# A change to a kernel

A Trainium2 kernel in Tile. Each change is traced through the code before it is run; then its result is given, and at the end why.

## The inputs

From the reference program:

~~~python
D_MODEL = 2048
BATCH = 1
SEQ = 256
DEPTH = 1
PLE_DIM = 256
D_CONV = D_MODEL // 2
CONV_K = 3
D_REC = D_MODEL // 2
HG_HEAD_DIM = 128
HG_HEADS = D_REC // HG_HEAD_DIM
HG_VDIM = D_REC // HG_HEADS
CHUNK = 64
EPS = 1e-6
LB_FLOOR = 1e-30
IN_SPLITS = [D_CONV, D_CONV, D_CONV, D_CONV,
             D_REC, D_REC, D_REC, D_REC,
             D_MODEL, D_MODEL]
IN_COLS = sum(IN_SPLITS)
kernel_name = "hybrid_shortconv_hgrn2_gated_merge"
_drawn_inputs = setup_inputs
def setup_inputs(seed: int = 0) -> dict:
    key = jax.random.key(seed)
    ks = jax.random.split(key, 16)
    f32 = jnp.float32
    nrm = lambda k, shp: jax.random.normal(k, shp, f32)
    return {
        "x": nrm(ks[0], (BATCH, SEQ, D_MODEL)),
        "p": nrm(ks[1], (DEPTH, BATCH, SEQ, PLE_DIM)),
        "norm_mix_g": 1.0 + 0.02 * nrm(ks[2], (DEPTH, D_MODEL)),
        "w_in": nrm(ks[3], (DEPTH, D_MODEL, IN_COLS)) * D_MODEL ** -0.5,
        "conv_w": nrm(ks[4], (DEPTH, CONV_K, D_CONV)) * CONV_K ** -0.5,
        "lb_param": 0.1 * nrm(ks[5], (DEPTH, D_REC)),
        "hg_norm_g": 1.0 + 0.02 * nrm(ks[6], (DEPTH, D_REC)),
        "w_a_out": nrm(ks[7], (DEPTH, D_CONV, D_MODEL)) * D_CONV ** -0.5,
        "w_b_out": nrm(ks[8], (DEPTH, D_REC, D_MODEL)) * D_REC ** -0.5,
        "w_o": nrm(ks[9], (DEPTH, D_MODEL, D_MODEL)) * D_MODEL ** -0.5,
        "ple_norm_g": 1.0 + 0.02 * nrm(ks[10], (DEPTH, D_MODEL)),
        "w_ple_gate": nrm(ks[11], (DEPTH, D_MODEL, D_MODEL)) * D_MODEL ** -0.5,
        "w_ple_proj": nrm(ks[12], (DEPTH, PLE_DIM, D_MODEL)) * PLE_DIM ** -0.5,
        "final_norm_g": 1.0 + 0.02 * nrm(ks[13], (D_MODEL,)),
    }
def setup_inputs(seed=0):
    import zlib
    import numpy as np
    out = dict(_drawn_inputs(seed))
    spreads = {}
    factors = {'norm_mix_g': 4.066,
     'hg_norm_g': 64.0,
     'ple_norm_g': 64.0,
     'final_norm_g': 7.689,
     'p': 8.0,
     'w_ple_gate': 8.0,
     'w_ple_proj': 8.0}
    for name, (base, spread) in spreads.items():
        noise = np.random.default_rng([zlib.crc32(name.encode()), seed]).standard_normal(out[name].shape)
        drawn = base * np.exp(spread * noise) if base else spread * noise
        out[name] = __import__('jax').numpy.asarray(drawn.astype(out[name].dtype))
    for name, factor in factors.items():
        out[name] = (out[name] * factor).astype(out[name].dtype)
    return out
~~~

## The kernel

This version passes the check below.

~~~python
from contextlib import ExitStack
import numpy as np
import concourse.bass as bass
import concourse.tile as tile
from concourse import mybir
from concourse._compat import with_exitstack
from concourse.masks import make_identity
F32 = mybir.dt.float32
F32R = mybir.dt.float32r
AF = mybir.ActivationFunctionType
ALU = mybir.AluOpType
PSUM = bass.MemoryType.PSUM
P = 128
T = 256
NT = T // P
D = 2048
KT = D // P
DC = 1024
DR = 1024
NH = 8
CW = 512
PLE = 256
EPS = 1e-6
LB_FLOOR = 1e-30
LB_MAX = 1.0 - 1e-6
SCAN = 64
LEVELS = [128, 64, 32, 16, 8, 4, 2]
_FIELD = {"c": 0, "b": 2, "xa": 4, "za": 6, "q": 8, "f": 10, "iv": 12, "og": 14, "ga": 16, "gb": 20}
IN_ORDER = [(n, j) for j in range(2) for n in ("f", "q", "iv", "og", "c", "xa", "za", "b")]
IN_ORDER += [(n, j) for j in range(4) for n in ("ga", "gb")]
PRM_GMIX, PRM_GPLE, PRM_GHG, PRM_LB, PRM_CONV = 0, 16, 32, 40, 48
PRM_N = 72
@with_exitstack
def hybrid_kernel(ctx, tc, xT, x, pT, prm, gfin, masks, w_in, w_a, w_b, w_o, w_pg, w_pp, out):
    nc = tc.nc
    const = ctx.enter_context(tc.tile_pool(name="const", bufs=1))
    wp = ctx.enter_context(tc.tile_pool(name="wp", bufs=1))
    small = ctx.enter_context(tc.tile_pool(name="small", bufs=1))
    ps = ctx.enter_context(tc.tile_pool(name="ps", bufs=1, space=PSUM))
    big = ctx.enter_context(tc.tile_pool(name="big", bufs=1))
    pools, closers = {}, {}
    def open_pool(name, side):
        closers[name] = ExitStack()
        pools[name] = closers[name].enter_context(
            tc.tile_pool(name=name, bufs=1, side=side, reuse_waits="tile")
        )
    def close_pool(name):
        closers.pop(name).close()
        del pools[name]
    open_pool("branch", "right")
    open_pool("tmp1", "right")
    state = {"tmp": "tmp1"}
    uid = [0]
    def nm(s):
        uid[0] += 1
        return f"{s}_{uid[0]}"
    def t4(tag="t4", bufs=None):
        bufs = bufs or {"tmp1": 9, "tmp2": 5, "tmp3": 5}[state["tmp"]]
        return pools[state["tmp"]].tile([P, 1024], F32, tag=tag, bufs=bufs, name=nm(tag))
    def bank(tag):
        return ps.tile([P, CW], F32, tag=tag, bufs=4, name=nm(tag))
    def sc(n, tag="sc", bufs=12):
        return small.tile([P, n], F32, tag=tag, bufs=bufs, name=nm(tag))
    class Weights:
        def __init__(self, dram):
            self.dram = dram
    stream = []
    loaded = {}
    parts = {}
    def load(pos):
        w, g, c = stream[pos]
        nch = w.shape[2]
        key = (id(w), g, c // 2)
        if key not in loaded:
            loaded[key] = wp.tile([P, 2, 2 * CW], F32, tag="raw", bufs=3, name=nm("raw"))
            if nch > 1 and pos >= 4:
                nc.sync.dma_start(out=loaded[key], in_=w[g, :, c : c + 2, :])
        if nch == 1 or pos < 4:
            nc.sync.dma_start(out=loaded[key][:, c % 2, :], in_=w[g, :, c, :])
        return loaded[key]
    def split(pos):
        w, g, c = stream[pos]
        src = load(pos)[:, c % 2, :]
        hi = wp.tile([P, 2 * CW], F32R, tag="whi", bufs=4, name=nm("whi"))
        lo = wp.tile([P, 2 * CW], F32R, tag="wlo", bufs=4, name=nm("wlo"))
        nc.scalar.activation(out=hi, in_=src, func=AF.Copy)
        nc.vector.tensor_tensor(out=lo, in0=src, in1=hi.bitcast(F32), op=ALU.subtract)
        parts[pos] = (hi, lo)
    prm_t = const.tile([P, PRM_N], F32, name="prm_t")
    nc.scalar.dma_start(out=prm_t, in_=prm)
    ident = const.tile([P, P], F32, name="ident")
    make_identity(nc, ident)
    mhalf = const.tile([P, 8], F32, name="mhalf")
    nc.gpsimd.memset(mhalf, -0.5)
    carry = const.tile([P, 1024], F32, name="carry")
    nc.gpsimd.memset(carry, 1.0)
    nc.gpsimd.memset(carry.rearrange("p (n c) -> p n c", c=SCAN)[:, :, 0:1], 0.0)
    mask_t = const.tile([P, len(LEVELS) + 1, P], mybir.dt.int32, name="mask_t")
    def gain(base, k):
        return prm_t[:, base + k : base + k + 1]
    def operand(pool, tag, n):
        return tuple(pool.tile([P, n, T], F32R, tag=tag + x, bufs=1, name=nm(tag + x)) for x in "hl")
    def put(op, k, src, scale=None):
        hi, lo = op[0][:, k, :], op[1][:, k, :]
        if scale is None:
            nc.scalar.activation(out=hi, in_=src, func=AF.Copy)
            nc.vector.tensor_tensor(out=lo, in0=src, in1=hi.bitcast(F32), op=ALU.subtract)
        else:
            nc.scalar.activation(out=hi, in_=src, func=AF.Identity, scale=scale)
            nc.vector.scalar_tensor_tensor(
                out=lo, in0=src, scalar=scale, in1=hi.bitcast(F32), op0=ALU.mult, op1=ALU.subtract
            )
    def rsqrt_of(ss, n, width, tag):
        v = sc(n, tag + "v", 2)
        nc.vector.tensor_scalar(
            out=v, in0=ss, scalar1=1.0 / width, scalar2=EPS, op0=ALU.mult, op1=ALU.add
        )
        r = sc(n, tag + "r", 2)
        nc.gpsimd.tensor_tensor(out=r, in0=v, in1=mhalf[:, :n], op=ALU.pow)
        return r
    def transposed(src, j_of, tag="s"):
        banks = []
        for half in range(2):
            b = bank(tag)
            for i in range(2):
                c = half * 2 + i
                for t in range(NT):
                    nc.tensor.transpose(
                        b[:, i * T + t * P : i * T + (t + 1) * P],
                        src[:, t * CW + c * P : t * CW + (c + 1) * P],
                        ident,
                    )
            banks.append(b)
        return banks
    def scaled(psum, dst):
        for t in range(NT):
            nc.scalar.activation(
                out=dst[:, t * CW : (t + 1) * CW], in_=psum[t], func=AF.Identity,
                scale=state["rstd1"][:, t : t + 1],
            )
    def sig(psum, dst):
        for t in range(NT):
            nc.scalar.activation(
                out=dst[:, t * CW : (t + 1) * CW], in_=psum[t], func=AF.Sigmoid,
                scale=state["rstd1"][:, t : t + 1],
            )
    def times(psum, other, dst):
        for t in range(NT):
            s = slice(t * CW, (t + 1) * CW)
            nc.vector.scalar_tensor_tensor(
                out=dst[:, s], in0=psum[t], scalar=state["rstd1"][:, t : t + 1], in1=other[:, s],
                op0=ALU.mult, op1=ALU.mult,
            )
    def ep_f(j, psum):
        fl = t4()
        scaled(psum, fl)
        yield
        bk = transposed(fl, None)
        yield
        sg, sn = t4(), t4()
        for h in range(2):
            s = slice(h * 512, (h + 1) * 512)
            nc.scalar.activation(out=sg[:, s], in_=bk[h], func=AF.Sigmoid)
            nc.scalar.activation(out=sn[:, s], in_=bk[h], func=AF.Sigmoid, scale=-1.0)
        yield
        kT = t4("kT", 1)
        for h in range(4):
            s = slice(h * T, (h + 1) * T)
            hd = j * 4 + h
            nc.vector.tensor_scalar(
                out=sg[:, s], in0=sg[:, s], scalar1=state["oml"][:, hd : hd + 1],
                scalar2=state["lbm"][:, hd : hd + 1], op0=ALU.mult, op1=ALU.add,
            )
            nc.vector.tensor_scalar(
                out=kT[:, s], in0=sn[:, s], scalar1=state["oml"][:, hd : hd + 1], scalar2=None,
                op0=ALU.mult,
            )
        yield
        lf = t4()
        nc.scalar.activation(out=lf, in_=sg, func=AF.Ln)
        yield
        b = t4("b", 1)
        nc.vector.tensor_tensor_scan(
            out=b, data0=carry, data1=lf, initial=0.0, op0=ALU.mult, op1=ALU.add
        )
        state["kT", j], state["b", j] = kT, b
    def ep_q(j, psum):
        sg, qt = t4(), t4()
        sig(psum, sg)
        times(psum, sg, qt)
        yield
        yield
        bk = transposed(qt, None)
        yield
        qT = t4("qT", 1)
        for h in range(2):
            nc.vector.tensor_copy(out=qT[:, h * 512 : (h + 1) * 512], in_=bk[h])
        state["qT", j] = qT
    def ep_iv(j, psum):
        v = t4("v", 1)
        scaled(psum, v)
        state["v", j] = v
        yield
    def ep_og(j, psum):
        sg, o = t4(), t4("og", 1)
        sig(psum, sg)
        times(psum, sg, o)
        state["og", j] = o
        yield
        yield
        yield from hgrn(j)
    def hgrn(j):
        kT, qT, b, v, og = (state[n, j] for n in ("kT", "qT", "b", "v", "og"))
        a = pools["tmp1"].tile([P, 2, 4, P], F32, tag="a", bufs=1, name=nm("a"))
        nc.gpsimd.memset(a, 0.0)
        aoff = pools["tmp1"].tile([P, 4, P], F32, tag="aoff", bufs=1, name=nm("aoff"))
        def products(lhs, rhs):
            bk = [bank("s") for _ in range(2)]
            for blk in range(2):
                for h in range(4):
                    s = slice(h * T + blk * P, h * T + (blk + 1) * P)
                    nc.tensor.matmul(
                        bk[blk][:, h * P : (h + 1) * P], lhs[:, s], rhs[:, s], start=True, stop=True
                    )
            return bk
        def keep(bk, lev):
            m = mask_t[:, lev : lev + 1, :].to_broadcast([P, 4, P])
            for blk in range(2):
                nc.vector.copy_predicated(
                    out=a[:, blk], mask=m, data=bk[blk].rearrange("p (h t) -> p h t", h=4)
                )
        def halves(ap, B):
            r = ap.rearrange("p (n two h) -> p n two h", two=2, h=B // 2)
            return r[:, :, 0, :], r[:, :, 1, :]
        def level(B, bb):
            n, h = 1024 // B, B // 2
            e, X = t4(), t4("X", 2)
            bl, br = halves(bb, B)
            el, er = halves(e, B)
            ref = bl[:, :, h - 1 : h].to_broadcast([P, n, h])
            if h > 1:
                nc.vector.tensor_tensor(out=el, in0=bl, in1=ref, op=ALU.subtract)
            else:
                nc.vector.memset(el, 0.0)
            if B > SCAN:
                src = br
            else:
                nc.gpsimd.tensor_tensor(out=er, in0=br, in1=ref, op=ALU.subtract)
                src = er
            nc.scalar.activation(out=el, in_=el, func=AF.Exp, scale=-1.0)
            nc.scalar.activation(out=er, in_=src, func=AF.Exp)
            xl, xr = halves(X, B)
            kl, _ = halves(kT, B)
            _, qr = halves(qT, B)
            nc.vector.tensor_tensor(out=xl, in0=el, in1=kl, op=ALU.mult)
            nc.gpsimd.tensor_tensor(out=xr, in0=er, in1=qr, op=ALU.mult)
            return X
        bk = products(kT, qT)
        yield
        yield
        keep(bk, len(LEVELS))
        X = level(LEVELS[0], b)
        yield
        yield
        for i in range(len(LEVELS)):
            nxt = level(LEVELS[i + 1], b) if i + 1 < len(LEVELS) else None
            bk = products(X, X)
            yield
            yield
            keep(bk, i)
            yield
            X = nxt
        b2 = t4()
        bv = b.rearrange("p (n two c) -> p n two c", two=2, c=SCAN)
        b2v = b2.rearrange("p (n two c) -> p n two c", two=2, c=SCAN)
        nc.gpsimd.tensor_copy(out=b2v[:, :, 0, :], in_=bv[:, :, 0, :])
        nc.vector.tensor_tensor(
            out=b2v[:, :, 1, :], in0=bv[:, :, 1, :],
            in1=bv[:, :, 0, SCAN - 1 : SCAN].to_broadcast([P, 8, SCAN]), op=ALU.add,
        )
        X = level(T, b2)
        yield
        yield
        bo = bank("s")
        for h in range(4):
            nc.tensor.matmul(
                bo[:, h * P : (h + 1) * P], X[:, h * T : h * T + P], X[:, h * T + P : (h + 1) * T],
                start=True, stop=True,
            )
        yield
        nc.vector.tensor_copy(out=aoff.rearrange("p h t -> p (h t)"), in_=bo)
        yield
        yield
        o = [bank("s") for _ in range(2)]
        for h in range(4):
            hs = slice(h * P, (h + 1) * P)
            nc.tensor.matmul(o[0][:, hs], a[:, 0, h, :], v[:, h * P : (h + 1) * P], start=True, stop=True)
            nc.tensor.matmul(o[1][:, hs], aoff[:, h, :], v[:, h * P : (h + 1) * P], start=True, stop=False)
            nc.tensor.matmul(
                o[1][:, hs], a[:, 1, h, :], v[:, CW + h * P : CW + (h + 1) * P], start=False, stop=True
            )
        yield
        osb, sq, yb = t4(), t4(), t4()
        ss = sc(8, "ssh", 2)
        for t in range(NT):
            s = slice(t * CW, (t + 1) * CW)
            nc.scalar.activation(out=osb[:, s], in_=o[t], func=AF.Copy)
        yield
        nc.gpsimd.tensor_tensor(out=sq, in0=osb, in1=osb, op=ALU.mult)
        yield
        nc.vector.tensor_reduce(
            out=ss, in_=sq.rearrange("p (n d) -> p n d", d=P), axis=mybir.AxisListType.X, op=ALU.add
        )
        rh = rsqrt_of(ss, 8, P, "rh")
        yield
        for n in range(8):
            s = slice(n * P, (n + 1) * P)
            nc.vector.scalar_tensor_tensor(
                out=yb[:, s], in0=osb[:, s], scalar=rh[:, n : n + 1], in1=og[:, s],
                op0=ALU.mult, op1=ALU.mult,
            )
        yield
        yield
        bk = transposed(yb, None)
        yield
        for h in range(2):
            for i in range(2):
                k = j * 4 + h * 2 + i
                put(state["ybT"], k, bk[h][:, i * T : (i + 1) * T], gain(PRM_GHG, k))
    def ep_c(j, psum):
        c = t4()
        scaled(psum, c)
        state["c", j] = c
        yield
    def ep_xa(j, psum):
        cx = t4()
        times(psum, state["c", j], cx)
        yield
        yield
        bk = transposed(cx, None)
        yield
        cv = t4("cv", 1)
        for h in range(2):
            for i in range(2):
                n = h * 2 + i
                k = j * 4 + n
                d, s = cv[:, n * T : (n + 1) * T], bk[h][:, i * T : (i + 1) * T]
                def w(tap):
                    c = PRM_CONV + tap * 8 + k
                    return prm_t[:, c : c + 1]
                nc.vector.tensor_scalar(out=d, in0=s, scalar1=w(2), scalar2=None, op0=ALU.mult)
                for back, tap in ((1, 1), (2, 0)):
                    nc.vector.scalar_tensor_tensor(
                        out=d[:, back:], in0=s[:, : T - back], scalar=w(tap), in1=d[:, back:],
                        op0=ALU.mult, op1=ALU.add,
                    )
            yield
        state["cv", j] = cv
    def ep_za(j, psum):
        sg, zs = t4(), t4()
        sig(psum, sg)
        times(psum, sg, zs)
        state["zs", j] = zs
        yield
    def ep_b(j, psum):
        bz = t4()
        times(psum, state["zs", j], bz)
        yield
        yield
        bk = transposed(bz, None)
        yield
        ya = t4()
        for h in range(2):
            s = slice(h * 512, (h + 1) * 512)
            nc.vector.tensor_tensor(out=ya[:, s], in0=state["cv", j][:, s], in1=bk[h], op=ALU.mult)
        yield
        hi, lo = (x[:, j * 4 : (j + 1) * 4, :].rearrange("p k t -> p (k t)") for x in state["yaT"])
        nc.scalar.activation(out=hi, in_=ya, func=AF.Copy)
        nc.vector.tensor_tensor(out=lo, in0=ya, in1=hi.bitcast(F32), op=ALU.subtract)
    def ep_ga(j, psum):
        g = t4("ga", 2)
        sig(psum, g)
        state["ga", j] = g
        yield
    def ep_gb(j, psum):
        g = t4("gb", 2)
        sig(psum, g)
        state["gb", j] = g
        yield
    def ep_a(j, psum):
        g = state["ga", j]
        for t in range(NT):
            s = slice(t * CW, (t + 1) * CW)
            nc.vector.tensor_tensor(out=g[:, s], in0=g[:, s], in1=psum[t], op=ALU.mult)
        yield
    def ep_bb(j, psum):
        ga, gb = state["ga", j], state["gb", j]
        for t in range(NT):
            s = slice(t * CW, (t + 1) * CW)
            nc.vector.tensor_tensor(out=gb[:, s], in0=gb[:, s], in1=psum[t], op=ALU.mult)
        nc.gpsimd.tensor_tensor(out=gb, in0=ga, in1=gb, op=ALU.add)
        yield
        yield
        bk = transposed(gb, None)
        yield
        for h in range(2):
            k = j * 4 + h * 2
            hi, lo = (x[:, k : k + 2, :].rearrange("p k t -> p (k t)") for x in state["mT"])
            nc.scalar.activation(out=hi, in_=bk[h], func=AF.Copy)
            nc.vector.tensor_tensor(out=lo, in0=bk[h], in1=hi.bitcast(F32), op=ALU.subtract)
    def ep_o(j, psum):
        xs = state["x"]
        src = t4()
        for t in range(NT):
            d = xs[:, t, j * CW : (j + 1) * CW]
            nc.vector.tensor_tensor(out=d, in0=d, in1=psum[t], op=ALU.add)
            nc.scalar.activation(
                out=src[:, t * CW : (t + 1) * CW], in_=d, func=AF.Square,
                accum_out=state["ss2"][:, t * 4 + j : t * 4 + j + 1],
            )
        yield
        bk = []
        for half in range(2):
            b = bank("s")
            for i in range(2):
                c = j * 4 + half * 2 + i
                for t in range(NT):
                    nc.tensor.transpose(
                        b[:, i * T + t * P : i * T + (t + 1) * P], xs[:, t, c * P : (c + 1) * P], ident
                    )
            bk.append(b)
        yield
        for h in range(2):
            for i in range(2):
                k = j * 4 + h * 2 + i
                put(state["x1T"], k, bk[h][:, i * T : (i + 1) * T], gain(PRM_GPLE, k))
        if j == 3:
            tot = sc(2, "tot2", 1)
            nc.vector.tensor_reduce(
                out=tot, in_=state["ss2"].rearrange("p (t j) -> p t j", t=NT),
                axis=mybir.AxisListType.X, op=ALU.add,
            )
            state["rstd2"] = rsqrt_of(tot, NT, D, "r2")
    def ep_pp(j, psum):
        pw = t4("pw", 2)
        for t in range(NT):
            nc.scalar.activation(out=pw[:, t * CW : (t + 1) * CW], in_=psum[t], func=AF.Copy)
        state["pw", j] = pw
        yield
    def ep_pg(j, psum):
        xs, pw, gt = state["x"], state["pw", j], t4()
        junk = t4()
        for t in range(NT):
            s = slice(t * CW, (t + 1) * CW)
            d = xs[:, t, j * CW : (j + 1) * CW]
            nc.scalar.activation(
                out=gt[:, s], in_=psum[t], func=AF.Sigmoid, scale=state["rstd2"][:, t : t + 1]
            )
            nc.vector.tensor_tensor(out=gt[:, s], in0=gt[:, s], in1=pw[:, s], op=ALU.mult)
            nc.vector.tensor_tensor(out=d, in0=d, in1=gt[:, s], op=ALU.add)
            nc.scalar.activation(
                out=junk[:, s], in_=d, func=AF.Square,
                accum_out=state["ss3"][:, t * 4 + j : t * 4 + j + 1],
            )
        yield
        for t in range(NT):
            d = xs[:, t, j * CW : (j + 1) * CW]
            eng = nc.vector if j == 3 else nc.gpsimd
            eng.tensor_tensor(out=d, in0=d, in1=state["gfin"][:, j * CW : (j + 1) * CW], op=ALU.mult)
        if j == 3:
            tot = sc(2, "tot3", 1)
            nc.vector.tensor_reduce(
                out=tot, in_=state["ss3"].rearrange("p (t j) -> p t j", t=NT),
                axis=mybir.AxisListType.X, op=ALU.add,
            )
            r = rsqrt_of(tot, NT, D, "r3")
            for t in range(NT):
                for h in range(2):
                    d = xs[:, t, h * 1024 : (h + 1) * 1024]
                    if h == 0:
                        nc.scalar.activation(out=d, in_=d, func=AF.Identity, scale=r[:, t : t + 1])
                    else:
                        nc.vector.tensor_scalar(
                            out=d, in0=d, scalar1=r[:, t : t + 1], scalar2=None, op0=ALU.mult
                        )
                    nc.sync.dma_start(out=out[:, t, h * 1024 : (h + 1) * 1024], in_=d)
    epilogues = {
        "f": ep_f, "q": ep_q, "iv": ep_iv, "og": ep_og, "c": ep_c, "xa": ep_xa, "za": ep_za, "b": ep_b,
        "ga": ep_ga, "gb": ep_gb, "A": ep_a, "B": ep_bb, "O": ep_o, "PG": ep_pg, "PP": ep_pp,
    }
    groups = []
    for n, (kind, j) in enumerate(IN_ORDER):
        groups.append((kind, j, w_in, n, "hT"))
        if kind == "gb":
            groups.append(("A", j, w_a, j, "yaT"))
            groups.append(("B", j, w_b, j, "ybT"))
    groups += [("O", j, w_o, j, "mT") for j in range(4)]
    for j in range(4):
        groups.append(("PP", j, w_pp, j, "pT"))
        groups.append(("PG", j, w_pg, j, "x1T"))
    steps = []
    for gi, (kind, j, w, g, op) in enumerate(groups):
        for c in range(w.shape[2]):
            stream.append((w, g, c))
            steps.append((gi, c))
    state["hT"] = operand(big, "x", KT)
    LEAD = 3
    xraw = []
    for i in range(4):
        r = t4()
        for n in range(2):
            k = 4 * i + 2 * n
            nc.scalar.dma_start(
                out=r.rearrange("p (k t) -> p k t", k=4)[:, 2 * n : 2 * n + 2, :], in_=xT[:, k : k + 2, :]
            )
        xraw.append(r)
    def put_x(i):
        for n in range(2):
            k = 2 * i + n
            put(state["hT"], k, xraw[k // 4][:, (k % 4) * T : (k % 4 + 1) * T], gain(PRM_GMIX, k))
    def begin():
        part = sc(4, "ss1", 1)
        for t in range(NT):
            for h in range(2):
                xs = t4()
                nc.sync.dma_start(out=xs, in_=x[:, t, h * 1024 : (h + 1) * 1024])
                n = 2 * t + h
                nc.scalar.activation(
                    out=xs, in_=xs, func=AF.Square, accum_out=part[:, n : n + 1]
                )
        ss = sc(2, "ss1s", 1)
        nc.vector.tensor_reduce(
            out=ss, in_=part.rearrange("p (t h) -> p t h", t=NT), axis=mybir.AxisListType.X, op=ALU.add
        )
        state["rstd1"] = rsqrt_of(ss, NT, D, "r1")
        nc.sync.dma_start(out=mask_t, in_=masks)
        lb = prm_t[:, PRM_LB : PRM_LB + NH]
        sh, ex, rc, sm, lba = (sc(NH, f"lb{i}", 1) for i in range(5))
        nc.vector.tensor_tensor(out=sh, in0=lb, in1=lb, op=ALU.subtract)
        nc.scalar.activation(out=ex, in_=sh, func=AF.Exp)
        nc.vector.reciprocal(out=rc, in_=ex)
        nc.vector.tensor_tensor(out=sm, in0=ex, in1=rc, op=ALU.mult)
        nc.vector.tensor_tensor(out=lba, in0=sm, in1=sm, op=ALU.subtract)
        lbc, lbm, oml = (sc(NH, f"lc{i}", 1) for i in range(3))
        nc.vector.tensor_scalar(
            out=lbc, in0=lba, scalar1=0.0, scalar2=LB_MAX, op0=ALU.max, op1=ALU.min
        )
        nc.vector.tensor_scalar(out=lbm, in0=lbc, scalar1=LB_FLOOR, scalar2=None, op0=ALU.max)
        nc.vector.tensor_scalar(
            out=oml, in0=lbc, scalar1=-1.0, scalar2=1.0, op0=ALU.mult, op1=ALU.add
        )
        state["lbm"], state["oml"] = lbm, oml
    def second_part():
        close_pool("tmp1")
        open_pool("m", "left")
        open_pool("tmp2", "right")
        state["tmp"] = "tmp2"
        state["mT"] = operand(pools["m"], "m", KT)
    def third_part():
        close_pool("tmp2")
        close_pool("branch")
        open_pool("tmp3", "right")
        state["tmp"] = "tmp3"
        xs = pools["tmp3"].tile([P, NT, D], F32, name="xs")
        for t in range(NT):
            nc.sync.dma_start(out=xs[:, t, :], in_=x[:, t, :])
        state["x"] = xs
        g = pools["tmp3"].tile([P, D], F32, name="gfin_t")
        nc.sync.dma_start(out=g, in_=gfin.partition_broadcast(P))
        state["gfin"] = g
        pr = t4()[:, : 2 * T]
        nc.sync.dma_start(out=pr.rearrange("p (k t) -> p k t", k=2), in_=pT)
        state["pT"] = operand(pools["tmp3"], "p", 2)
        hi, lo = (v.rearrange("p k t -> p (k t)") for v in state["pT"])
        nc.scalar.activation(out=hi, in_=pr, func=AF.Copy)
        nc.vector.tensor_tensor(out=lo, in0=pr, in1=hi.bitcast(F32), op=ALU.subtract)
        state["ss2"] = sc(8, "ss2", 1)
        state["ss3"] = sc(8, "ss3", 1)
    def advance():
        for e in list(active):
            try:
                next(e)
            except StopIteration:
                active.remove(e)
    def finish():
        n = 0
        while active:
            advance()
            n += 1
        if n:
            print("late epilogues:", n)
    active = []
    psum = None
    for pos, (gi, c) in enumerate(steps):
        kind, j, w, g, opname = groups[gi]
        if pos == 0:
            for q in range(LEAD):
                put_x(q)
                split(q)
        if pos + LEAD < len(steps):
            if pos + LEAD < 8:
                put_x(pos + LEAD)
            split(pos + LEAD)
        if pos == 5:
            begin()
        if c == 0:
            psum = [bank("g") for _ in range(NT)]
        hi, lo = parts.pop(pos)
        oh, ol = state[opname]
        nch = w.shape[2]
        for i in range(2):
            k = 2 * c + i
            wh, wl = hi[:, i * CW : (i + 1) * CW], lo[:, i * CW : (i + 1) * CW]
            first, last = k == 0, k == 2 * nch - 1
            for t in range(NT):
                ts = slice(t * P, (t + 1) * P)
                nc.tensor.matmul(psum[t], oh[:, k, ts], wh, start=first, stop=False)
                nc.tensor.matmul(psum[t], oh[:, k, ts], wl, start=False, stop=False)
                nc.tensor.matmul(psum[t], ol[:, k, ts], wh, start=False, stop=last)
        advance()
        if kind == "O" and j == 0 and c == nch - 3:
            finish()
            third_part()
        if c == nch - 1:
            if kind == "f" and j == 0:
                for n in ("yaT", "ybT"):
                    state[n] = operand(pools["branch"], n, DC // P)
            if kind == "ga" and j == 0:
                finish()
                second_part()
            if kind == "O" and j == 0:
                state["x1T"] = operand(big, "x", KT)
            active.append(epilogues[kind](j, psum))
            try:
                next(active[-1])
            except StopIteration:
                active.pop()
    finish()
    close_pool("tmp3")
    close_pool("m")
def _chunks(w):
    k, n = w.shape
    v = w.reshape(k // 256, 2, P, n // CW, CW)
    return np.ascontiguousarray(v.transpose(3, 2, 0, 1, 4)).reshape(n // CW, P, k // 256, 2 * CW)
def _features(v):
    return v.reshape(-1, P).T
def _level_masks():
    s, t = np.meshgrid(np.arange(P), np.arange(P), indexing="ij")
    m = [(s // B == t // B) & (s % B < B // 2) & (t % B >= B // 2) for B in LEVELS] + [s == t]
    return np.ascontiguousarray(np.stack(m, 1).astype(np.int32))
def kernel(**inputs):
    import concourse.bacc as bacc
    from concourse.bass_utils import run_bass_kernel_spmd
    a = {k: np.asarray(v) for k, v in inputs.items()}
    x2 = a["x"].reshape(T, D)
    w_in = a["w_in"].reshape(D, -1)
    cols = np.concatenate([np.arange((_FIELD[n] + j) * CW, (_FIELD[n] + j + 1) * CW) for n, j in IN_ORDER])
    prm = np.concatenate(
        [
            _features(a["norm_mix_g"].reshape(-1)),
            _features(a["ple_norm_g"].reshape(-1)),
            _features(a["hg_norm_g"].reshape(-1)),
            _features(a["lb_param"].reshape(-1)),
            _features(a["conv_w"].reshape(-1)),
        ],
        1,
    )
    arrays = {
        "xT": np.ascontiguousarray(x2.reshape(T, KT, P).transpose(2, 1, 0)),
        "x": np.ascontiguousarray(x2.reshape(NT, P, D).transpose(1, 0, 2)),
        "pT": np.ascontiguousarray(a["p"].reshape(T, PLE // P, P).transpose(2, 1, 0)),
        "prm": np.ascontiguousarray(prm),
        "gfin": np.ascontiguousarray(a["final_norm_g"].reshape(D)),
        "masks": _level_masks(),
        "w_in": _chunks(w_in[:, cols]),
        "w_a": _chunks(a["w_a_out"].reshape(DC, D)),
        "w_b": _chunks(a["w_b_out"].reshape(DR, D)),
        "w_o": _chunks(a["w_o"].reshape(D, D)),
        "w_pg": _chunks(a["w_ple_gate"].reshape(D, D)),
        "w_pp": _chunks(a["w_ple_proj"].reshape(PLE, D)),
    }
    nc = bacc.Bacc("TRN2", target_bir_lowering=False, num_devices=1)
    args = [
        nc.dram_tensor(f"in_{n}", v.shape, mybir.dt.from_np(v.dtype), kind="ExternalInput").ap()
        for n, v in arrays.items()
    ]
    out = nc.dram_tensor("out_0", (P, NT, D), F32, kind="ExternalOutput").ap()
    with tile.TileContext(nc) as tc:
        hybrid_kernel(tc, *args, out)
    r = run_bass_kernel_spmd(nc, [{f"in_{n}": v for n, v in arrays.items()}], core_ids=[0])
    got = r.results[0]["out_0"]
    return np.ascontiguousarray(got.transpose(1, 0, 2)).reshape(1, T, D)
~~~

## The check

Each version is built for the chip and then run in the instruction-level simulator with its race detector on. The run must end, and the outputs must be finite and agree with the reference within bounds. A version can fail by a data race, a semaphore race, a deadlock, NaN or inf, wrong values, a read of memory that it has not written, or a refusal by the build. The simulator fills memory that was never written with NaN and refuses most reads of bytes that still belong to an earlier tile. Tile gives a tile its slot at its first write; tiles of one tag take their slots in the order in which the code first writes them, while other ready work may be reordered; a deadlock over slots is found when the kernel is built.

## Change 1, to the kernel above

~~~diff
--- before.py
+++ after.py
@@ -24,7 +24,7 @@
 LB_FLOOR = 1e-30
 LB_MAX = 1.0 - 1e-6
 SCAN = 64
-LEVELS = [128, 64, 32, 16, 8, 4, 2]
+LEVELS = [128, 64, 32, 16, 8, 4]
 _FIELD = {"c": 0, "b": 2, "xa": 4, "za": 6, "q": 8, "f": 10, "iv": 12, "og": 14, "ga": 16, "gb": 20}
 IN_ORDER = [(n, j) for j in range(2) for n in ("f", "q", "iv", "og", "c", "xa", "za", "b")]
 IN_ORDER += [(n, j) for j in range(4) for n in ("ga", "gb")]
@@ -55,7 +55,7 @@
         uid[0] += 1
         return f"{s}_{uid[0]}"
     def t4(tag="t4", bufs=None):
-        bufs = bufs or {"tmp1": 9, "tmp2": 5, "tmp3": 5}[state["tmp"]]
+        bufs = bufs or {"tmp1": 8, "tmp2": 5, "tmp3": 5}[state["tmp"]]
         return pools[state["tmp"]].tile([P, 1024], F32, tag=tag, bufs=bufs, name=nm(tag))
     def bank(tag):
         return ps.tile([P, CW], F32, tag=tag, bufs=4, name=nm(tag))
@@ -95,7 +95,7 @@
     carry = const.tile([P, 1024], F32, name="carry")
     nc.gpsimd.memset(carry, 1.0)
     nc.gpsimd.memset(carry.rearrange("p (n c) -> p n c", c=SCAN)[:, :, 0:1], 0.0)
-    mask_t = const.tile([P, len(LEVELS) + 1, P], mybir.dt.int32, name="mask_t")
+    mask_t = const.tile([P, len(LEVELS) + 4, P], mybir.dt.int32, name="mask_t")
     def gain(base, k):
         return prm_t[:, base + k : base + k + 1]
     def operand(pool, tag, n):
@@ -151,6 +151,8 @@
                 out=dst[:, s], in0=psum[t], scalar=state["rstd1"][:, t : t + 1], in1=other[:, s],
                 op0=ALU.mult, op1=ALU.mult,
             )
+    def segments(ap):
+        return ap.rearrange("p (h k s c) -> p h k s c", h=4, k=2, c=SCAN)
     def ep_f(j, psum):
         fl = t4()
         scaled(psum, fl)
@@ -176,14 +178,28 @@
                 op0=ALU.mult,
             )
         yield
-        lf = t4()
-        nc.scalar.activation(out=lf, in_=sg, func=AF.Ln)
-        yield
-        b = t4("b", 1)
+        lf, last = t4(), sc(8, "lfl", 2)
+        lv, fv = segments(lf), segments(sg)
+        nc.gpsimd.memset(lv[:, :, 1, :, 0:1], 0.0)
+        nc.scalar.activation(out=lv[:, :, 0], in_=fv[:, :, 0], func=AF.Ln)
+        nc.scalar.activation(
+            out=lv[:, :, 1, :, 1:], in_=fv[:, :, 1, :, : SCAN - 1], func=AF.Ln
+        )
+        nc.scalar.activation(
+            out=last.rearrange("p (h s) -> p h s", h=4), in_=fv[:, :, 1, :, SCAN - 1], func=AF.Ln
+        )
+        yield
+        b, tot = t4("b", 1), sc(16, "tot", 2)
         nc.vector.tensor_tensor_scan(
             out=b, data0=carry, data1=lf, initial=0.0, op0=ALU.mult, op1=ALU.add
         )
-        state["kT", j], state["b", j] = kT, b
+        bv, tv = segments(b), tot.rearrange("p (h k s) -> p h k s", h=4, k=2)
+        nc.vector.tensor_copy(out=tv[:, :, 0], in_=bv[:, :, 0, :, SCAN - 1])
+        nc.vector.tensor_tensor(
+            out=tv[:, :, 1], in0=bv[:, :, 1, :, SCAN - 1],
+            in1=last.rearrange("p (h s) -> p h s", h=4), op=ALU.add,
+        )
+        state["kT", j], state["b", j], state["tot", j] = kT, b, tot
     def ep_q(j, psum):
         sg, qt = t4(), t4()
         sig(psum, sg)
@@ -210,86 +226,119 @@
         yield
         yield from hgrn(j)
     def hgrn(j):
-        kT, qT, b, v, og = (state[n, j] for n in ("kT", "qT", "b", "v", "og"))
-        a = pools["tmp1"].tile([P, 2, 4, P], F32, tag="a", bufs=1, name=nm("a"))
+        kT, qT, b, tot, v, og = (state[n, j] for n in ("kT", "qT", "b", "tot", "v", "og"))
+        tmp = pools["tmp1"]
+        a = tmp.tile([P, 2, 4, P], F32, tag="a", bufs=1, name=nm("a"))
         nc.gpsimd.memset(a, 0.0)
-        aoff = pools["tmp1"].tile([P, 4, P], F32, tag="aoff", bufs=1, name=nm("aoff"))
-        def products(lhs, rhs):
-            bk = [bank("s") for _ in range(2)]
-            for blk in range(2):
-                for h in range(4):
-                    s = slice(h * T + blk * P, h * T + (blk + 1) * P)
-                    nc.tensor.matmul(
-                        bk[blk][:, h * P : (h + 1) * P], lhs[:, s], rhs[:, s], start=True, stop=True
-                    )
+        both = tmp.tile([P, 4, P], F32, tag="both", bufs=1, name=nm("both"))
+        nc.gpsimd.memset(both, 0.0)
+        aoff = tmp.tile([P, 4, P], F32, tag="aoff", bufs=1, name=nm("aoff"))
+        def products(X):
+            bk = bank("s")
+            for h in range(4):
+                s = slice(h * P, (h + 1) * P)
+                nc.tensor.matmul(bk[:, s], X[:, 0, h, :], X[:, 1, h, :], start=True, stop=True)
             return bk
-        def keep(bk, lev):
-            m = mask_t[:, lev : lev + 1, :].to_broadcast([P, 4, P])
-            for blk in range(2):
-                nc.vector.copy_predicated(
-                    out=a[:, blk], mask=m, data=bk[blk].rearrange("p (h t) -> p h t", h=4)
-                )
+        def keep(dst, mask, src):
+            nc.vector.copy_predicated(
+                out=dst, mask=mask_t[:, mask : mask + 1, :].to_broadcast([P, 4, P]), data=src
+            )
+        def heads(ap):
+            return ap.rearrange("p (h t) -> p h t", h=4)
         def halves(ap, B):
             r = ap.rearrange("p (n two h) -> p n two h", two=2, h=B // 2)
             return r[:, :, 0, :], r[:, :, 1, :]
-        def level(B, bb):
+        def tiles(ap, B):
+            return ap.rearrange("p (h k n two c) -> p h k n two c", h=4, k=2, two=2, c=B // 2)
+        def combine(e, B):
+            X = t4("X", 2).rearrange("p (w h t) -> p w h t", w=2, h=4)
+            ev, kv, qv = tiles(e, B), tiles(kT, B), tiles(qT, B)
+            xv = X.rearrange("p w h (n two c) -> p w h n two c", two=2, c=B // 2)
+            for w, blk, half, src, eng in (
+                (0, 0, 0, kv, nc.vector), (0, 1, 1, kv, nc.gpsimd),
+                (1, 1, 0, qv, nc.vector), (1, 0, 1, qv, nc.gpsimd),
+            ):
+                eng.tensor_tensor(
+                    out=xv[:, w, :, :, half, :], in0=ev[:, :, blk, :, half, :], in1=src[:, :, blk, :, half, :],
+                    op=ALU.mult,
+                )
+            return X
+        def level(B):
             n, h = 1024 // B, B // 2
-            e, X = t4(), t4("X", 2)
-            bl, br = halves(bb, B)
+            e = t4()
+            bl, br = halves(b, B)
             el, er = halves(e, B)
-            ref = bl[:, :, h - 1 : h].to_broadcast([P, n, h])
-            if h > 1:
+            if B > SCAN:
+                nc.scalar.activation(out=el, in_=halves(y, B)[0], func=AF.Exp, scale=-1.0)
+                nc.scalar.activation(out=er, in_=br, func=AF.Exp)
+            else:
+                ref = bl[:, :, h - 1 : h].to_broadcast([P, n, h])
                 nc.vector.tensor_tensor(out=el, in0=bl, in1=ref, op=ALU.subtract)
-            else:
-                nc.vector.memset(el, 0.0)
-            if B > SCAN:
-                src = br
-            else:
                 nc.gpsimd.tensor_tensor(out=er, in0=br, in1=ref, op=ALU.subtract)
-                src = er
-            nc.scalar.activation(out=el, in_=el, func=AF.Exp, scale=-1.0)
-            nc.scalar.activation(out=er, in_=src, func=AF.Exp)
-            xl, xr = halves(X, B)
-            kl, _ = halves(kT, B)
-            _, qr = halves(qT, B)
-            nc.vector.tensor_tensor(out=xl, in0=el, in1=kl, op=ALU.mult)
-            nc.gpsimd.tensor_tensor(out=xr, in0=er, in1=qr, op=ALU.mult)
-            return X
-        bk = products(kT, qT)
-        yield
-        yield
-        keep(bk, len(LEVELS))
-        X = level(LEVELS[0], b)
+                nc.scalar.activation(out=el, in_=el, func=AF.Exp, scale=-1.0)
+                nc.scalar.activation(out=er, in_=er, func=AF.Exp)
+            return combine(e, B)
+        y = t4("y", 1)
+        nc.vector.tensor_tensor(
+            out=y.rearrange("p (n c) -> p n c", c=SCAN), in0=b.rearrange("p (n c) -> p n c", c=SCAN),
+            in1=tot.rearrange("p (n o) -> p n o", o=1).to_broadcast([P, 16, SCAN]), op=ALU.subtract,
+        )
+        yield
+        X = level(LEVELS[0])
         yield
         yield
         for i in range(len(LEVELS)):
-            nxt = level(LEVELS[i + 1], b) if i + 1 < len(LEVELS) else None
-            bk = products(X, X)
+            nxt = level(LEVELS[i + 1]) if i + 1 < len(LEVELS) else None
+            bk = products(X)
             yield
             yield
-            keep(bk, i)
+            keep(both, i, heads(bk))
             yield
             X = nxt
-        b2 = t4()
-        bv = b.rearrange("p (n two c) -> p n two c", two=2, c=SCAN)
-        b2v = b2.rearrange("p (n two c) -> p n two c", two=2, c=SCAN)
-        nc.gpsimd.tensor_copy(out=b2v[:, :, 0, :], in_=bv[:, :, 0, :])
+        e = t4()
+        el, er = halves(e, P)
+        yl, yr = halves(y, P)
         nc.vector.tensor_tensor(
-            out=b2v[:, :, 1, :], in0=bv[:, :, 1, :],
-            in1=bv[:, :, 0, SCAN - 1 : SCAN].to_broadcast([P, 8, SCAN]), op=ALU.add,
-        )
-        X = level(T, b2)
-        yield
-        yield
-        bo = bank("s")
-        for h in range(4):
-            nc.tensor.matmul(
-                bo[:, h * P : (h + 1) * P], X[:, h * T : h * T + P], X[:, h * T + P : (h + 1) * T],
-                start=True, stop=True,
-            )
+            out=el, in0=yl,
+            in1=tot.rearrange("p (n s) -> p n s", s=2)[:, :, 1:2].to_broadcast([P, 8, SCAN]), op=ALU.subtract,
+        )
+        nc.scalar.activation(out=el, in_=el, func=AF.Exp, scale=-1.0)
+        nc.scalar.activation(out=er, in_=yr, func=AF.Exp, scale=-1.0)
+        X = t4("X", 2).rearrange("p (w h t) -> p w h t", w=2, h=4)
+        ev, kv, qv = (z.rearrange("p (h k t) -> p h k t", h=4, k=2) for z in (e, kT, qT))
+        nc.vector.tensor_tensor(out=X[:, 0], in0=ev[:, :, 0], in1=kv[:, :, 0], op=ALU.mult)
+        nc.gpsimd.tensor_tensor(out=X[:, 1], in0=ev[:, :, 1], in1=qv[:, :, 1], op=ALU.mult)
+        f, rf = (t4()[:, :512] for _ in range(2))
+        bl, br = halves(b, 2)
+        nc.vector.tensor_tensor(
+            out=f.rearrange("p (n c) -> p n c", c=1), in0=br, in1=bl, op=ALU.subtract
+        )
+        nc.scalar.activation(out=f, in_=f, func=AF.Exp)
+        nc.vector.reciprocal(out=rf, in_=f)
+        yield
+        yield
+        bo = products(X)
+        k2, q2 = tiles(kT, 2), tiles(qT, 2)
+        fv, rv = (z.rearrange("p (h k n) -> p h k n", h=4, k=2) for z in (f, rf))
+        for blk in range(2):
+            kk, qq = k2[:, :, blk, :, 1 - blk, 0], q2[:, :, blk, :, 1 - blk, 0]
+            nc.vector.tensor_tensor(out=kk, in0=kk, in1=rv[:, :, blk], op=ALU.mult)
+            nc.gpsimd.tensor_tensor(out=qq, in0=qq, in1=fv[:, :, blk], op=ALU.mult)
+            keep(a[:, blk], len(LEVELS) + blk, both)
         yield
         nc.vector.tensor_copy(out=aoff.rearrange("p h t -> p (h t)"), in_=bo)
         yield
+        bk = [bank("s") for _ in range(2)]
+        for blk in range(2):
+            for h in range(4):
+                s = slice(h * T + blk * P, h * T + (blk + 1) * P)
+                nc.tensor.matmul(
+                    bk[blk][:, h * P : (h + 1) * P], kT[:, s], qT[:, s], start=True, stop=True
+                )
+        yield
+        yield
+        for blk in range(2):
+            keep(a[:, blk], len(LEVELS) + 2 + blk, heads(bk[blk]))
         yield
         o = [bank("s") for _ in range(2)]
         for h in range(4):
@@ -349,9 +398,12 @@
                     c = PRM_CONV + tap * 8 + k
                     return prm_t[:, c : c + 1]
                 nc.vector.tensor_scalar(out=d, in0=s, scalar1=w(2), scalar2=None, op0=ALU.mult)
-                for back, tap in ((1, 1), (2, 0)):
+                for tap, to, fr, n_ in (
+                    (1, 1, 0, P - 1), (1, P, P + 1, P - 1), (1, T - 1, P - 1, 1),
+                    (0, 2, 0, P - 2), (0, P, P + 2, P - 2), (0, T - 2, P - 1, 1), (0, T - 1, P - 2, 1),
+                ):
                     nc.vector.scalar_tensor_tensor(
-                        out=d[:, back:], in0=s[:, : T - back], scalar=w(tap), in1=d[:, back:],
+                        out=d[:, to : to + n_], in0=s[:, fr : fr + n_], scalar=w(tap), in1=d[:, to : to + n_],
                         op0=ALU.mult, op1=ALU.add,
                     )
             yield
@@ -646,13 +698,17 @@
     return v.reshape(-1, P).T
 def _level_masks():
     s, t = np.meshgrid(np.arange(P), np.arange(P), indexing="ij")
-    m = [(s // B == t // B) & (s % B < B // 2) & (t % B >= B // 2) for B in LEVELS] + [s == t]
+    levels = [(s // B == t // B) & (s % B // (B // 2) != t % B // (B // 2)) for B in LEVELS]
+    rest = s // 2 == t // 2
+    m = levels + [(s < t) & ~rest, (s > t) & ~rest, (s <= t) & rest, (s >= t) & rest]
     return np.ascontiguousarray(np.stack(m, 1).astype(np.int32))
+def _in_order(v):
+    return np.concatenate([v[:P], v[: P - 1 : -1]], 0)
 def kernel(**inputs):
     import concourse.bacc as bacc
     from concourse.bass_utils import run_bass_kernel_spmd
     a = {k: np.asarray(v) for k, v in inputs.items()}
-    x2 = a["x"].reshape(T, D)
+    x2, p2 = _in_order(a["x"].reshape(T, D)), _in_order(a["p"].reshape(T, PLE))
     w_in = a["w_in"].reshape(D, -1)
     cols = np.concatenate([np.arange((_FIELD[n] + j) * CW, (_FIELD[n] + j + 1) * CW) for n, j in IN_ORDER])
     prm = np.concatenate(
@@ -668,7 +724,7 @@
     arrays = {
         "xT": np.ascontiguousarray(x2.reshape(T, KT, P).transpose(2, 1, 0)),
         "x": np.ascontiguousarray(x2.reshape(NT, P, D).transpose(1, 0, 2)),
-        "pT": np.ascontiguousarray(a["p"].reshape(T, PLE // P, P).transpose(2, 1, 0)),
+        "pT": np.ascontiguousarray(p2.reshape(T, PLE // P, P).transpose(2, 1, 0)),
         "prm": np.ascontiguousarray(prm),
         "gfin": np.ascontiguousarray(a["final_norm_g"].reshape(D)),
         "masks": _level_masks(),
@@ -689,4 +745,4 @@
         hybrid_kernel(tc, *args, out)
     r = run_bass_kernel_spmd(nc, [{f"in_{n}": v for n, v in arrays.items()}], core_ids=[0])
     got = r.results[0]["out_0"]
-    return np.ascontiguousarray(got.transpose(1, 0, 2)).reshape(1, T, D)
+    return _in_order(got.transpose(1, 0, 2).reshape(T, D)).reshape(1, T, D)
~~~

### Trace

1. Hunks in order.
- `LEVELS` loses 2, leaving six levels.
- Tag `t4` in tmp1 goes from 9 to 8 slots.
- `mask_t` grows from 8 to 10 planes.
- `segments`: view h=4, k=2, s=2, c=64.
- `ep_f`: `lf` is written by a memset and two Ln, shifted for block 1. New `last`, `tot`.
- `hgrn`: new tags `both`, `y`; `products` uses one bank; new `combine`, `f`, `rf`; `kT` and `qT` are rescaled in place.
- `ep_xa`: seven convolution pieces.
- Host: new masks; `_in_order` reverses rows 128..255 of x, p and the output.

2. Order. `v[: P - 1 : -1]` yields rows 255..128, so position p of block 1 holds time 255−p. Applying it twice restores the order.

3. Convolution. Tap 1 needs time−1. Block 0: columns 1..127 from 0..126. Block 1: column c from c+1, for 128..254. Column 255 (time 128) reads column 127. Tap 0: columns 128..253 read c+2. Column 254 (time 129) reads 127, and column 255 (time 128) reads 126. All seven pieces match.

4. `lf` coverage. Block 0 is written whole; block 1 gets column 0 from `memset(lv[:, :, 1, :, 0:1], 0.0)` and columns 1..63 from Ln. With `carry` zero at each segment start, `b` is an inclusive prefix in block 0 and an exclusive prefix in block 1. `tot` is b[63] in block 0 and b[63]+`last` in block 1, the full segment sums. Dim counts: `lv[:, :, 0]` has free dims h and a contiguous s·c; `lv[:, :, 1, :, 1:]` has h, s, c, three free dims. All of these stay inside the row, on SBUF.

5. Levels B ≤ 64, with L the log gate and ref = b at the end of the left half.
- Block 0: key s on the left gets exp(ref−b_s), query t on the right exp(b_t−ref). The product is the decay over (s, t].
- Block 1: the key sits at larger position ps, the query at pt < ps. The decay covers positions [pt, ps), which is b_ps − b_pt for an exclusive prefix. The query gets exp(ref−b_pt), the key exp(b_ps−ref). Both exponents are ≤ 0 and the product is right.
- `combine` builds X0 = [k block 0 left, k block 1 right] and X1 = [q block 1 left, q block 0 right]. The entry with s left and t right is block 0; s right and t left is block 1. The mask `s % B // (B // 2) != t % B // (B // 2)` keeps exactly those. All four quarters of X are written.

6. B=128. `el` = exp(tot₀−b), `er` = exp(b). Block 0: the key decays to the end of segment 0, and the query takes its inclusive prefix. Block 1: the query sums [pt, 64) and the key sums [64, ps). Correct.

7. Cross block. Block 0 key: left exp(tot₀−b+tot₁), right exp(tot₁−b), the decay up to time 127. Block 1 query: the sum over [pt, 128), given by the same formulas with the exclusive prefix. `tot` viewed as (n=8, s=2) pairs with `halves(y, P)`, n = h·2+k. The product `bo` = X0ᵀX1 gives aoff[s, pt], and `o[1]` is indexed by position, like `v` and `og`.

8. Pair level. f = exp(b[2n+1]−b[2n]).
- Block 0: f = exp(L[2n+1]); the odd element (`1 - blk` = 1) has k divided and q multiplied by f. Entry (2n, 2n+1) gets f, and the diagonal gets f/f = 1.
- Block 1: f = exp(L[2n]); the even element is scaled. Key 2n+1 with query 2n needs L[2n], and gets it.
- Masks 6/7 (`~rest`) split `both` by triangle and masks 8/9 take the pairs. The index runs to 9 of 10 planes. `a` and `both` are memset first.
- The in-place writes to `kk`, `qq` follow the reads by X in program order, and Tile tracks that write-after-read.

9. Does `rf` overflow? The reference inputs scale `norm_mix_g` by 4.066, so the f logit has a deviation near 4.07. Over 262144 values the extreme is about −19 to −20, so f ≈ 2e-9 to 6e-9 and rf ≈ 5e8, finite. `lbm` = 1e-30 keeps Ln finite, and even L = −69 gives rf = 1e30. |b| is about 64·1.8 ≈ 115, so the subtraction errs by about 1e-5, as in the old level 2. The diagonal uses one f for both factors, so that error cancels. The Trainium skill, "ScalarE: Activation LUTs", gives exp up to 165 ULP, about 2e-5 relative, and points to VectorE for the reciprocal, which is what the code uses.

10. Are eight `t4` slots enough? A write can deadlock over slots only if all slots are held by tiles with an access still to come, its own reads included. Group order: f, q, iv, og, c, xa, za, b, eight steps each. `hgrn` starts two steps after og ends; its yields number 1+2+18 = 21 before `e`, so `e` falls at step 23 after og, in group b's predecessor za (steps 17–24).
- c is allocated at step 8 and read at step 16 by `times`.
- `cx` is allocated at 16 and transposed at 18.
- At step 23: `e`, `f`, `rf`, three live.
- At step 24: `sg`, `zs`. `e` and `sg` are already read; `f`, `rf` are read at 25; `zs` lives to 32.
- At step 32: `bz`, with `osb, sq, yb` near 32–37 and `ya` at 35. `zs` dies at 32. That gives at most five with readers still ahead.
- For j=0, ep_f of j=1 starts at step 40, when `yb` is transposed near 38.
- At the start, four `xraw` are read by `put_x` up to pos 4, then four `xs` are each read at once.
The peak stays under 8. Each level's `e` dies inside `combine`.

11. Tag `X`, two slots. `nxt` is written while the current X awaits `products(X)`, and the earlier X was read a trip before. The cross X follows the last `products`. Two suffice.

12. Tag `s`, four banks. Levels take one bank, read two steps later. `ep_xa` takes two at step 18, read at 19–20, so three at most. `bo` at 25 is read at 26; `bk` ×2 at 27 are read at 29; `o` ×2 at 30 are read at 31; ep_b ×2 at 34 are read at 35; the `yb` transposes come at about 38. This stays within four. Each `products` matmul has `start=True, stop=True` on its own columns. The Trainium skill, "PSUM — Partial Sum Buffer", states that such a start clears bits, not data, so earlier columns survive. The `o[1]` pairs remain adjacent.

13. Space: −4 KiB (`t4`), +4 KiB (`y`), +2 KiB (`both`), +1 KiB in `mask_t`, and under 0.2 KiB of small tiles: about +3.2 KiB. The total for phase one, in bytes:
- wp: 3·8192 + 8·4096 = 57344.
- big: 32768. branch: 32768.
- const: 288+512+32+4096+5120 = 10048.
- `t4`: 32768. kT, b, qT, v, og, cv, y: 28672. X: 8192.
- a, both, aoff: 8192.
- small: under 1500.
The sum is about 212252, against 208 KiB = 212992, which the Trainium skill, "SBUF — State Buffer", gives as approximately usable. The old total was about 209000. Small tags at 32-byte padding: about 25 slots, 64 bytes at most, roughly 900 bytes, so about 211700. It fits by about 1 KiB; the exact limit is not in the printed lines.

14. Operand legality. `combine` slices give h, n, c, three free dims. GpSimd touches SBUF only. `keep(..., both)` has SBUF inputs that all start at partition 0. The broadcast of `tot` has step 0 on a later dim, inside its row.

15. Weighing. The algebra, coverage and slot counts close. The remaining risks are the 1 KiB space margin and overflow in `rf`. The riskiest new access is the in-place `kk` × `rv`, closed by the matching `qq` × `fv` and the input range. A pass is expected.

Verdict before the run: it passes the check (chance of passing: 77 in 100).

### Result

The version passed the check.

## Why change 1 passed

A near version read memory that it had not written, or went out of bounds:

~~~text
RuntimeError: Attempt to read data for sbuf tensor both_149_850 (id: 145) accessed memory that's partially uninitialized
~~~

From that version to this one:

~~~diff
--- before.py
+++ after.py
@@ -232,4 +232,5 @@
         nc.gpsimd.memset(a, 0.0)
         both = tmp.tile([P, 4, P], F32, tag="both", bufs=1, name=nm("both"))
+        nc.gpsimd.memset(both, 0.0)
         aoff = tmp.tile([P, 4, P], F32, tag="aoff", bufs=1, name=nm("aoff"))
         def products(X):
~~~

The most fragile place is the new tile `both`. Apart from its memset, only `keep(both, i, heads(bk))` writes it, under the six level masks.

Each level mask needs s and t in different halves of one block, and the smallest level is now 4. The entries with `s // 2 == t // 2` are therefore never selected: 2 columns per partition per head, 256 of 16384. Afterwards `keep(a[:, blk], len(LEVELS) + blk, both)` passes the whole tile as `data`.

The line `nc.gpsimd.memset(both, 0.0)` defines every byte first. The near version lacks only that line and stops with `both_149_850` "partially uninitialized". The message names the tile but not the instruction; the read is likely that last `keep`.

The rule comes from the check and the message: most reads whose access pattern covers unwritten bytes are refused, and here the mask did not excuse it. Masks 6 and 7 carry `~rest`, so neither takes those entries, and the omission is likely harmless on the chip (not run).

In the earlier kernel the predicated copies went straight into `a`, which `nc.gpsimd.memset(a, 0.0)` protected.

The trace in hindsight. The forecast was right. Step 8 held the deciding fact, "`a` and `both` are memset first", but did not show that the level masks leave the pair entries of `both` unwritten. Step 15 ranked `kk` × `rv` as the riskiest access instead.

False counts: step 10, "`osb, sq, yb` near 32–37" and "`yb` is transposed near 38"; step 12, "at about 38". Recounted, `osb` is written at 31, `sq` at 32 and `yb` at 34, and `yb` is transposed at 36 with `put` at 37. The slot and bank conclusions stand. Step 13's "about 25 slots" and "roughly 900 bytes" are also false: `small` has 25 tags but 36 slots, 1216 bytes at 32-byte padding, which makes the total 211968; its bound of 1500 and its margin of about 1 KiB still hold.

Step 13 rested on an unprinted space limit and an estimate of the small tiles; step 9 rested on an estimated input range. The pass settles both for the build and the simulator.

To carry over. When a change adds a tile that is filled only by `copy_predicated` and later read whole, take the union of the masks and check that a memset covers what they leave out, even if the reader's mask discards those entries.
